# Gate and up biases of the expert blocks held as three bf16 parts and added by one bf16 matmul per half

A Trainium2 kernel in raw Bass, reviewed for correctness before it was run.

## The reference

~~~python
import math
import jax, jax.numpy as jnp
from jax import lax
import numpy as np
D_MODEL = 1024
BATCH = 1
SEQ = 256
DEPTH = 1
C_CONV = D_MODEL
K_CONV = 31
HEAD_DIM = 64
N_HEADS = D_MODEL // HEAD_DIM
N_KV_HEADS = N_HEADS // 8
GROUP = N_HEADS // N_KV_HEADS
WINDOW = 128
Q_BLOCK = 128
N_EXPERTS = 32
TOP_K = 4
D_FF = D_MODEL
SWIGLU_LIMIT = 7.0
SWIGLU_ALPHA = 1.702
MOE_BLOCK = 128
EPS = 1e-5
N_GLU = 2 * C_CONV
N_Q = N_HEADS * HEAD_DIM
N_KV = N_KV_HEADS * HEAD_DIM
N_GATE = 2 * D_MODEL
N_IN = N_GLU + N_Q + 2 * N_KV + N_GATE
kernel_name = "hybrid_conformer_swa_sink_alibi_moe"
def rms_norm(x, g):
    xf = x.astype(jnp.float32)
    y = xf * lax.rsqrt(jnp.mean(xf * xf, axis=-1, keepdims=True) + EPS)
    return (y * g.astype(jnp.float32)).astype(x.dtype)
def layer_norm(x, g, b):
    xf = x.astype(jnp.float32)
    mu = jnp.mean(xf, axis=-1, keepdims=True)
    var = jnp.mean(jnp.square(xf - mu), axis=-1, keepdims=True)
    y = (xf - mu) * lax.rsqrt(var + EPS)
    return (y * g.astype(jnp.float32) + b.astype(jnp.float32)).astype(x.dtype)
def alibi_slopes(n_heads):
    return jnp.asarray([2.0 ** (-8.0 * (i + 1) / n_heads) for i in range(n_heads)], dtype=jnp.float32)
def conformer_conv(a, b, conv_w, conv_b, ln_g, ln_b, w_o, b_o):
    u = a * jax.nn.sigmoid(b)
    u = lax.conv_general_dilated(
        u, conv_w[:, None, :].astype(u.dtype), window_strides=(1,),
        padding=[(K_CONV - 1, 0)], dimension_numbers=("NWC", "WIO", "NWC"),
        feature_group_count=C_CONV) + conv_b
    u = jax.nn.silu(layer_norm(u, ln_g, ln_b))
    return u @ w_o + b_o
def sliding_window_attention(q, k, v, sinks):
    B, T = q.shape[0], q.shape[1]
    nb = T // Q_BLOCK
    qb = q.reshape(B, nb, Q_BLOCK, N_KV_HEADS, GROUP, HEAD_DIM)
    def band(t):
        cur = t.reshape(B, nb, Q_BLOCK, N_KV_HEADS, HEAD_DIM)
        prev = jnp.pad(t, ((0, 0), (Q_BLOCK, 0), (0, 0), (0, 0)))[:, :T]
        prev = prev.reshape(B, nb, Q_BLOCK, N_KV_HEADS, HEAD_DIM)
        return jnp.concatenate([prev, cur], axis=2)
    kb, vb = band(k), band(v)
    scale = 1.0 / math.sqrt(HEAD_DIM)
    s = jnp.einsum("bnqkgd,bnskd->bnkgqs", qb, kb).astype(jnp.float32) * scale
    qi = jnp.arange(Q_BLOCK)[:, None]
    sj = jnp.arange(2 * Q_BLOCK)[None, :]
    dist = (qi + Q_BLOCK - sj).astype(jnp.float32)
    key_pos = jnp.arange(nb)[:, None] * Q_BLOCK - Q_BLOCK + jnp.arange(2 * Q_BLOCK)[None, :]
    valid = ((dist >= 0) & (dist < WINDOW))[None] & (key_pos >= 0)[:, None, :]
    slopes = alibi_slopes(N_HEADS).reshape(N_KV_HEADS, GROUP)
    s = s - slopes[:, :, None, None] * dist
    s = jnp.where(valid[None, :, None, None], s, -jnp.inf)
    sink = sinks.astype(jnp.float32).reshape(N_KV_HEADS, GROUP)[None, None, :, :, None, None]
    m = jnp.maximum(jnp.max(s, axis=-1, keepdims=True), sink)
    p = jnp.exp(s - m)
    p = p / (jnp.sum(p, axis=-1, keepdims=True) + jnp.exp(sink - m))
    o = jnp.einsum("bnkgqs,bnskd->bnqkgd", p.astype(v.dtype), vb)
    return o.reshape(B, T, N_HEADS * HEAD_DIM)
def moe_ffn(h, w_router, b_router, w_gate, b_gate, w_up, b_up, w_down, b_down):
    B, T, D = h.shape
    N = B * T
    hf = h.reshape(N, D)
    logits = (hf @ w_router + b_router).astype(jnp.float32)
    top_v, top_e = lax.top_k(logits, TOP_K)
    top_w = jax.nn.softmax(top_v, axis=-1)
    A = N * TOP_K
    flat_e = top_e.reshape(A)
    flat_tok = jnp.repeat(jnp.arange(N, dtype=jnp.int32), TOP_K)
    flat_w = top_w.reshape(A)
    order = jnp.argsort(flat_e, stable=True)
    sorted_e = flat_e[order]
    counts = jnp.bincount(flat_e, length=N_EXPERTS)
    padded = ((counts + MOE_BLOCK - 1) // MOE_BLOCK) * MOE_BLOCK
    pad_end = jnp.cumsum(padded)
    pad_start = pad_end - padded
    start = jnp.cumsum(counts) - counts
    dest = pad_start[sorted_e] + jnp.arange(A) - start[sorted_e]
    n_blocks = (A + N_EXPERTS * (MOE_BLOCK - 1) + MOE_BLOCK - 1) // MOE_BLOCK
    P = n_blocks * MOE_BLOCK
    row_tok = jnp.zeros((P,), jnp.int32).at[dest].set(flat_tok[order])
    row_w = jnp.zeros((P,), jnp.float32).at[dest].set(flat_w[order])
    block_start = jnp.arange(n_blocks) * MOE_BLOCK
    block_e = jnp.minimum(jnp.sum(block_start[:, None] >= pad_end[None, :], axis=1), N_EXPERTS - 1)
    xb = hf[row_tok].reshape(n_blocks, MOE_BLOCK, D)
    def expert_block(args):
        xblk, e = args
        g = xblk @ w_gate[e] + b_gate[e]
        u = xblk @ w_up[e] + b_up[e]
        g = jnp.minimum(g, SWIGLU_LIMIT)
        u = jnp.clip(u, -SWIGLU_LIMIT, SWIGLU_LIMIT)
        a = (u + 1.0) * (g * jax.nn.sigmoid(SWIGLU_ALPHA * g))
        return a @ w_down[e] + b_down[e]
    yb = lax.map(expert_block, (xb, block_e)).reshape(P, D)
    y = jnp.zeros((N, D), jnp.float32).at[row_tok].add(yb.astype(jnp.float32) * row_w[:, None])
    return y.astype(h.dtype).reshape(B, T, D)
def setup_inputs(seed: int = 0) -> dict:
    key = jax.random.key(seed)
    ks = jax.random.split(key, 26)
    f = jnp.float32
    nrm = lambda k, shape, s: jax.random.normal(k, shape, f) * s
    D, F, E = D_MODEL, D_FF, N_EXPERTS
    return {
        "x": nrm(ks[0], (BATCH, SEQ, D), 1.0),
        "g_mix": 1.0 + nrm(ks[1], (D,), 0.05),
        "w_in": nrm(ks[2], (D, N_IN), D ** -0.5),
        "b_in": nrm(ks[3], (N_IN,), 0.02),
        "conv_w": nrm(ks[4], (K_CONV, C_CONV), K_CONV ** -0.5),
        "conv_b": nrm(ks[5], (C_CONV,), 0.02),
        "conv_ln_g": 1.0 + nrm(ks[6], (C_CONV,), 0.05),
        "conv_ln_b": nrm(ks[7], (C_CONV,), 0.02),
        "w_conv_out": nrm(ks[8], (C_CONV, D), C_CONV ** -0.5),
        "b_conv_out": nrm(ks[9], (D,), 0.02),
        "attn_sinks": nrm(ks[10], (N_HEADS,), 0.5),
        "w_attn_out": nrm(ks[11], (N_Q, D), N_Q ** -0.5),
        "b_attn_out": nrm(ks[12], (D,), 0.02),
        "w_out": nrm(ks[13], (D, D), D ** -0.5),
        "g_ffn": 1.0 + nrm(ks[14], (D,), 0.05),
        "w_router": nrm(ks[15], (D, E), D ** -0.5),
        "b_router": nrm(ks[16], (E,), 0.01),
        "w_gate": nrm(ks[17], (E, D, F), D ** -0.5),
        "b_gate": nrm(ks[18], (E, F), 0.02),
        "w_up": nrm(ks[19], (E, D, F), D ** -0.5),
        "b_up": nrm(ks[20], (E, F), 0.02),
        "w_down": nrm(ks[21], (E, F, D), F ** -0.5),
        "b_down": nrm(ks[22], (E, D), 0.02),
        "g_final": 1.0 + nrm(ks[23], (D,), 0.05),
    }
def reference(x, g_mix, w_in, b_in, conv_w, conv_b, conv_ln_g, conv_ln_b, w_conv_out,
              b_conv_out, attn_sinks, w_attn_out, b_attn_out, w_out, g_ffn, w_router,
              b_router, w_gate, b_gate, w_up, b_up, w_down, b_down, g_final):
    B, T, D = x.shape
    for _ in range(DEPTH):
        h = rms_norm(x, g_mix)
        z = h @ w_in + b_in
        o0 = 0
        glu_a = z[..., o0:o0 + C_CONV]; o0 += C_CONV
        glu_b = z[..., o0:o0 + C_CONV]; o0 += C_CONV
        q = z[..., o0:o0 + N_Q].reshape(B, T, N_HEADS, HEAD_DIM); o0 += N_Q
        k = z[..., o0:o0 + N_KV].reshape(B, T, N_KV_HEADS, HEAD_DIM); o0 += N_KV
        v = z[..., o0:o0 + N_KV].reshape(B, T, N_KV_HEADS, HEAD_DIM); o0 += N_KV
        gate_conv = jax.nn.sigmoid(z[..., o0:o0 + D]); o0 += D
        gate_attn = jax.nn.sigmoid(z[..., o0:o0 + D])
        y_conv = conformer_conv(glu_a, glu_b, conv_w, conv_b, conv_ln_g, conv_ln_b,
                                w_conv_out, b_conv_out)
        y_attn = sliding_window_attention(q, k, v, attn_sinks) @ w_attn_out + b_attn_out
        x = x + (gate_conv * y_conv + gate_attn * y_attn) @ w_out
        x = x + moe_ffn(rms_norm(x, g_ffn), w_router, b_router, w_gate, b_gate,
                        w_up, b_up, w_down, b_down)
    return rms_norm(x, g_final)
_drawn_inputs = setup_inputs
def setup_inputs(seed=0):
    import zlib
    import numpy as np
    out = dict(_drawn_inputs(seed))
    spreads = {}
    factors = {'conv_ln_b': 3.074, 'b_gate': 6.501, 'b_up': 8.0, 'b_down': 6.139}
    for name, (base, spread) in spreads.items():
        noise = np.random.default_rng([zlib.crc32(name.encode()), seed]).standard_normal(out[name].shape)
        drawn = base * np.exp(spread * noise) if base else spread * noise
        out[name] = __import__('jax').numpy.asarray(drawn.astype(out[name].dtype))
    for name, factor in factors.items():
        out[name] = (out[name] * factor).astype(out[name].dtype)
    return out
~~~

## The kernel before

This version passed the check below.

Parts that the change does not touch are left out, as marked.

~~~python
import concourse.bass as bass
from concourse import mybir
from contextlib import ExitStack
P = 128
D = 1024
T = 256
TT = T // P
C = D // P
KTAPS = 31
HD = 64
NH = 16
NE = 32
TOPK = 4
CAP = 64
EPS = 1e-5
LIMIT = 7.0
ALPHA = 1.702
SCALE = HD ** -0.5
SLOPES = [2.0 ** (-8.0 * (h + 1) / NH) for h in range(NH)]
NEG = -1e30
EXTRA = T * TOPK // CAP - 1
PASSES = T // CAP
NBLK = NE + EXTRA
SLOTS = 12
PIECE = 2048
COLS = PIECE // C
KPP = PIECE // D
N_GLU, N_Q, N_KV = 2 * D, D, 2 * 2 * HD
GLU_COLS = [off + COLS * i for i in range(D // COLS) for off in (0, D)]
IN_COLS = GLU_COLS + [N_GLU + COLS * i for i in range((N_Q + N_KV + 2 * D) // COLS)]
NZ = len(IN_COLS)
N_GLUP = len(GLU_COLS)
N_QP = N_Q // COLS
KV_PIECE = N_GLUP + N_QP
GATE0 = KV_PIECE + 1
NO = D // COLS
NW = D // (P * KPP)
# ... lines 38 to 40 left out
FRONT = WOUT0 + NW
EROWS = 4
EPIECE = EROWS * D
EW = D // (P * EROWS)
MPE = 3 * EW
MSLOTS = 10
CYCLE = 5
assert CYCLE * MPE % MSLOTS == 0
VEC = {}
# ... lines 50 to 54 left out
VROWS = _row
def build(nc, t_in, out):
    f32, bf16, i32 = mybir.dt.float32, mybir.dt.bfloat16, mybir.dt.int32
    ALU = mybir.AluOpType
    ACT = mybir.ActivationFunctionType
    X = mybir.AxisListType.X
    ctx = ExitStack()
    with ctx:
        def sb(name, shape, dt=f32):
            return ctx.enter_context(nc.sbuf_tensor(name, shape, dt))
        def sem(name):
            return ctx.enter_context(nc.semaphore(name))
        U_LEN, ATTN_LEN = C * (KTAPS - 1 + T), 9 * 4 * P
# ... lines 68 to 85 left out
        gates = part(GATES0_, 2 * C, T)
        xh = sb("x_normed", [P, TT, D])
        cv = sb("conv_out", [P, C, T])
        kpad = sb("kT_zero_padded", [P, 4, T])
        vT = sb("vT", [P, T])
        v = sb("v_tok", [P, TT, P])
        attn = part(ATTN0_, ATTN_LEN)
        sc = attn[:, 0:6 * 4 * P].rearrange("p (b j s) -> p b j s", b=2, j=4)
        pt = attn[:, 6 * 4 * P:].rearrange("p (k s) -> p k s", k=3)
        vrows = attn[0:VROWS, 0:P]
        cw = attn[:, P:P + C * KTAPS].rearrange("p (c k) -> p c k", c=C)
        sigb = sb("glu_sigmoid", [P, 2, 2, T])
        vecs = sb("vectors", [P, VROWS])
        gfours = sb("g_ffn_by_fours", [P, C])
        rows_d = sb("conv_w_rows_then_biases", [2 * NE, D])
        cwrows = rows_d[0:KTAPS, :]
        ident = sb("ident", [P, P])
        ident4 = sb("four_idents", [P, NE])
        ones = sb("ones", [P, P])
        ones_h = sb("ones_bf16", [P, P], bf16)
        before = sb("strictly_before", [P, P], bf16)
        ndist = sb("minus_distance", [P, 2 * P])
        iota = sb("slot_iota", [P, 2, CAP])
        sinks = sb("sinks", [P, NH])
        brt = sb("b_router", [P, NE])
        wrt = sb("w_router", [P, C, NE])
# ... lines 112 to 116 left out
        sneg = sb("softmax_minus_max", [P, 2, 2, 4])
        ssum = sb("softmax_sum", [P, 2, 2, 4])
        ssnk = sb("softmax_sink", [P, 2, 2, 4])
        sinks8 = sb("sinks_over_scale", [P, NH])
        m8 = sb("top8", [P, TT, 8])
        quota = sb("router_small", [P, 4, TT])
        member_h = sb("member_bf16", [P, TT, NE], bf16)
        wts = sb("weights", [P, TT, NBLK + 1])
        rank = sb("ranks", [P, TT, NBLK + 1])
        ehot = sb("expert_onehot", [2 * NE, NBLK + 1])
        epart = sb("expert_of_partition", [2 * NE, 1])
        nblk_f = sb("n_blocks_f", [P, 2])
        nblk_i = sb("n_blocks", [P, 1], i32)
        eid_i = sb("expert_ids", [P, EXTRA], i32)
        def over(t, off, *dims):
            flat = t[:].rearrange("p a b -> p (a b)") if len(t.shape) == 3 else t[:]
            n = 1
            for d in dims:
                n *= d
            ap = flat[:, off:off + n]
# ... lines 137 to 140 left out
            return ap
        cen = cv
        sq = over(u, 0, C, T)
        glu_work = sigb[:].rearrange("p a b c -> p (a b c)")
        ln_means, ln_stds, ln_rstds, ln_sums = (glu_work[:, k * T:(k + 1) * T] for k in range(4))
        oT = qT
        hfT = cv
        rt = over(kpad, 0, 6 * TT, NE).rearrange("p (k t) e -> p k t e", k=6)
        wT = vT[0:NE, :]
        logits, member, cnt, flag = (over(kpad, 384, TT, NE), over(kpad, 448, TT, NE), over(kpad, 512, NE),
                                     over(kpad, 544, PASSES - 1, NE))
        slots = [part(off, EPIECE) for off in (HT0, 10 * PIECE, ATTN0_, 0, 2 * PIECE, QT0, 4 * PIECE, 6 * PIECE,
                                               8 * PIECE, X0)]
        xT, actT = over(gates, PIECE, 4, 2, CAP), over(gates, PIECE + 512, 4, 2, CAP)
        yb, xg = over(gates, PIECE + 1024, 512), over(gates, PIECE + 1536, 512)
        sig = xg
        gmin, hidden = over(cv, 0, 512), over(cv, 512, 512)
        uclip = hidden
        sel = over(cv, 1024, TT, CAP)
        selw = over(cv, 1152, TT, 2 * CAP)
        swT = over(cv, 1408, TT, P)
        bsel = over(cv, 1664, CAP)
        bdown = glu_work
        bgate, bup = rows_d[0:NE, :], rows_d[NE:2 * NE, :]
        gfin = glu_work
        ysum = xh
        logit_parts = over(kpad, 640, TT, P)
        tab = over(gates, 0, EXTRA, (PASSES - 1) * NE)
        tab2 = over(gates, 1536, EXTRA, (PASSES - 1) * NE)
        rel = over(kpad, 0, PASSES - 1, NE)
        pos, blockno, eids, zero96, enum = (over(kpad, 96, 96), over(kpad, 192, EXTRA), over(kpad, 208, EXTRA),
                                            over(kpad, 224, 96), over(kpad, 320, NE))
        bank = [ctx.enter_context(nc.psum_tensor(f"bank{i}", [P, 512], f32)) for i in range(8)]
        Y = [[bank[2 * t + h] for h in range(2)] for t in range(TT)]
        A, B, G, DN = bank[4], bank[5], bank[6], bank[7]
        ROUTER_BANKS = ((0, 1), (2, 7))
        x_loaded = [sem(f"x_loaded{t}") for t in range(TT)]
        vecs_loaded, small_loaded, k_swapped = sem("vecs_loaded"), sem("small_loaded"), sem("k_swapped")
        gfours_loaded = sem("gfours_loaded")
        bgu_loaded, bdown_loaded, gfin_loaded, out_stored = sem("bgu_loaded"), sem("bdown_loaded"), sem("gfin_loaded"), sem("out_stored")
        moe_full = [sem(f"moe_full{i}") for i in range(MSLOTS)]
        further_full = [sem(f"further_full{i}") for i in range(MPE)]
        slot_full = [sem(f"slot_full{i}") for i in range(SLOTS)]
        piece_done = sem("piece_done")
        consts = sem("consts")
        u_zero, u_ready = sem("u_zero"), sem("u_ready")
        squares, squares_dve, stds = sem("squares"), sem("squares_dve"), sem("stds")
        z_out, gates_on = sem("z_out"), sem("gates_on")
        ln_sq, ln_std, ln_sig = sem("ln_sq"), sem("ln_std"), sem("ln_sig")
        exps, pt_out, ot_out = sem("exps"), sem("pt_out"), sem("ot_out")
        vecsT, cwT, xTp = sem("vecsT"), sem("cwT"), sem("xTp")
        vtr, s_done, pt_done, pv_done, ln_mean, ln_var = (sem("vtr"), sem("s_done"), sem("pt_done"), sem("pv_done"),
                                                          sem("ln_mean"), sem("ln_var"))
        hfT_done, logit_done, rank_done = sem("hfT_done"), sem("logit_done"), sem("rank_done")
        dve = sem("dve_step")
        vecs_out, cw_out, xh_ready, hT_ready, v_out = sem("vecs_out"), sem("cw_out"), sem("xh_ready"), sem("hT_ready"), sem("v_out")
        taps = sem("taps")
        s_masked, p_ready = sem("s_masked"), sem("p_ready")
# ... lines 199 to 211 left out
        y_done, gain_on, ysum_ready, ysum_ready2 = sem("y_done"), sem("gain_on"), sem("ysum_ready"), sem("ysum_ready2")
        def vec(name, c, rows=slice(0, P)):
            return vecs[rows, VEC[name][0] + c:VEC[name][0] + c + 1]
        def by_cols(n):
# ... lines 216 to 236 left out
        def _(sp):
            for t in range(TT):
                sp.dma_start(x[:, t, :], t_in["x"][0, t * P:(t + 1) * P, :]).then_inc(x_loaded[t], 16)
            for name, (row, n) in VEC.items():
                sp.dma_start(vrows[row:row + n, :], t_in[name].rearrange("(c p) -> c p", p=P)).then_inc(vecs_loaded, 16)
            sp.dma_start(cwrows, t_in["conv_w"]).then_inc(vecs_loaded, 16)
            def fetch(n, dst, src):
                if n >= SLOTS:
                    sp.wait_ge(piece_done, n - SLOTS + 1)
                sp.dma_start(dst, src).then_inc(slot_full[n % SLOTS], 16)
            w_in = t_in["w_in"].rearrange("(c p) n -> p c n", p=P)
            for n, col in enumerate(IN_COLS):
# ... lines 249 to 305 left out
        def _(pool):
            own = [0]
            def step(ins):
                own[0] += 1
                ins.then_inc(consts, 1)
                pool.wait_ge(consts, own[0])
            step(pool.memset(ident[:], 0.0))
            step(pool.affine_select(out=ident[:], in_=ident[:], compare_op=ALU.not_equal, fill=1.0, base=0,
# ... lines 314 to 317 left out
            pool.memset(kpad[:], 0.0).then_inc(k_zeroed, 1)
            pool.dma_start(sinks[:], t_in["attn_sinks"].partition_broadcast(P)).then_inc(small_loaded, 16)
            pool.dma_start(brt[:], t_in["b_router"].partition_broadcast(P)).then_inc(small_loaded, 16)
            pool.dma_start(wrt[:], t_in["w_router"].rearrange("(c p) e -> p c e", p=P)).then_inc(small_loaded, 16)
            pool.dma_start(gfours[:].rearrange("p (i k) -> p i k", k=EROWS),
                           t_in["g_ffn"].rearrange("(i p k) -> p i k", p=P, k=EROWS)).then_inc(gfours_loaded, 16)
            step(pool.memset(ones[:], 1.0))
            step(pool.memset(ones_h[:], 1.0))
            step(pool.memset(before[:], 1.0))
            step(pool.affine_select(out=before[:], in_=before[:], compare_op=ALU.is_gt, fill=0.0, base=0,
                                    pattern=[[1, P]], channel_multiplier=-1))
            step(pool.iota(ndist[:], pattern=[[1, 2 * P]], base=-P, channel_multiplier=-1,
                           allow_small_or_imprecise_dtypes=True))
            step(pool.affine_select(out=ndist[:], in_=ndist[:], compare_op=ALU.is_ge, fill=NEG, base=P,
                                    pattern=[[-1, 2 * P]], channel_multiplier=1))
            step(pool.affine_select(out=ndist[:], in_=ndist[:], compare_op=ALU.is_ge, fill=NEG, base=-1,
                                    pattern=[[1, 2 * P]], channel_multiplier=-1))
            step(pool.iota(iota[:], pattern=[[0, 2], [1, CAP]], base=1, channel_multiplier=0,
                           allow_small_or_imprecise_dtypes=True))
            for rows in (slice(0, NE), slice(NE, 2 * NE)):
                step(pool.iota(epart[rows, :], pattern=[[0, 1]], base=0, channel_multiplier=1,
                               allow_small_or_imprecise_dtypes=True))
            step(pool.memset(rank[:], 0.0))
            step(pool.memset(wts[:], 0.0))
            step(pool.memset(ehot[:], 0.0))
            for rows in (slice(0, NE), slice(NE, 2 * NE)):
                step(pool.affine_select(out=ehot[rows, 0:NE], in_=ehot[rows, 0:NE], compare_op=ALU.not_equal, fill=1.0,
                                        base=0, pattern=[[-1, NE]], channel_multiplier=1))
            pool.wait_ge(u_zero, 1)
            for i in range(N_GLUP // 2):
                pool.wait_ge(z_out, 2 * i + 2)
                pool.tensor_tensor(u[:, 2 * i:2 * i + 2, KTAPS - 1:], u[:, 2 * i:2 * i + 2, KTAPS - 1:],
                                   sigb[:, i % 2], ALU.mult).then_inc(u_ready, 1)
            pool.wait_ge(cwT, 1)
            pool.dma_start(bgate, t_in["b_gate"]).then_inc(bgu_loaded, 16)
            pool.dma_start(bup, t_in["b_up"]).then_inc(bgu_loaded, 16)
            pool.wait_ge(silu_ready, 1)
            pool.dma_start(bdown[0:NE, :], t_in["b_down"]).then_inc(bdown_loaded, 16)
            pool.wait_ge(bdown_used, 1)
            pool.dma_start(gfin, t_in["g_final"].partition_broadcast(P)).then_inc(gfin_loaded, 16)
        @block.scalar
        def _(act):
            act.wait_ge(consts, 3)
            act.preload_act_table(ACT.Sqrt)
            for t in range(TT):
                act.wait_ge(x_loaded[t], 16)
                act.activation(xh[:, t, :], x[:, t, :], ACT.Square, accum_out=ss[:, 0, t:t + 1]).then_inc(squares, 1)
                act.wait_ge(squares, t + 1)
                act.activation(std[:, 0, t:t + 1], ss[:, 0, t:t + 1], ACT.Sqrt, scale=1.0 / D, bias=eps[:, 0:1]).then_inc(stds, 1)
            act.wait_ge(vecs_out, 1)
            def evacuate(n, dst, func=ACT.Identity):
                act.wait_ge(piece_done, n + 1)
                for j in range(2):
                    last = act.activation(dst[j], bank[n % 3][:, j * T:(j + 1) * T], func,
                                          bias=vec("b_in", IN_COLS[n] // P + j))
                return last.then_inc(z_out, 1)
            for i in range(N_GLUP // 2):
# ... lines 375 to 390 left out
            act.activation(vT[:], bank[KV_PIECE % 3][:, T:2 * T], ACT.Identity,
                           bias=vec("b_in", IN_COLS[KV_PIECE] // P + 1)).then_inc(z_out, 1)
            act.wait_ge(z_out, KV_PIECE + 1)
            for g in range(2):
# ... lines 395 to 397 left out
            def transposed_probs(q):
                if q >= 1:
                    act.wait_ge(pv_done, q)
                for k in range(3):
                    act.wait_ge(pt_done, 3 * q + k + 1)
                    act.activation(pt[:, k, :], bank[6 + k % 2][:], ACT.Copy).then_inc(pt_out, 1)
            def attention_out(q):
                act.wait_ge(pv_done, q + 1)
# ... lines 406 to 430 left out
            act.wait_ge(ln_var, 1)
            act.activation(ln_stds, bank[3][:, 0:T], ACT.Sqrt, scale=1.0 / D, bias=eps[:, 0:1]).then_inc(ln_std, 1)
            attention_out(1)
            transposed_probs(2)
            act.wait_ge(ln_z, 1)
            act.activation(sq, cen[:], ACT.Sigmoid).then_inc(ln_sig, 1)
            gate_piece(7)
            attention_out(2)
            act.wait_ge(z_out, NZ)
            act.activation(gates[:], gates[:], ACT.Sigmoid).then_inc(gates_on, 1)
            exponentials(3)
            transposed_probs(3)
            attention_out(3)
            act.preload_act_table(ACT.Sqrt)
            for t in range(TT):
                act.wait_ge(xnew_ready, t + 1)
                act.activation(xh[:, t, :], x[:, t, :], ACT.Square, accum_out=ss[:, 1, t:t + 1]).then_inc(squares, 1)
            act.wait_ge(squares, 2 * TT)
            act.activation(std[:, 1, :], ss[:, 1, :], ACT.Sqrt, scale=1.0 / D, bias=eps[:, 0:1]).then_inc(stds, 1)
            act.preload_act_table(ACT.Exp)
            act.wait_ge(rstd_ready, 1)
            for t in range(TT):
                act.activation(by_fours(xh[:, t, :]), in_rows(x[:, t, :]), ACT.Copy, scale=rstd[:, 1, t:t + 1]).then_inc(xh_ready, 1)
            act.wait_ge(le_ready, 1)
            act.activation(rt[:, 4], rt[:, 4], ACT.Exp).then_inc(le_exp, 1)
            def copy_xg(k):
                act.wait_ge(gathered, k + 1)
                act.activation(xg, G[:], ACT.Copy).then_inc(xg_out, 1)
            def moe_block(b, then_gather=True):
                act.wait_ge(gmin_ready, b + 1)
# ... lines 461 to 464 left out
                act.wait_ge(actT_done, b + 1)
                act.activation(actT, A[:].rearrange("p (k h s) -> p k h s", k=4, h=2), ACT.Copy).then_inc(actT_out, 1)
                act.wait_ge(swT_done, b + 2)
                act.activation(swT, B[:, 0:T].rearrange("p (t s) -> p t s", t=TT), ACT.Copy).then_inc(swT_out, 1)
                act.wait_ge(piece_done, b * MPE + (FRONT + 3 * EW))
                act.activation(yb, DN[:], ACT.Copy).then_inc(yb_out, 1)
            copy_xg(0)
            with act.Fori(0, NE - 1) as b:
# ... lines 473 to 481 left out
            def half_scaled(t):
                act.wait_ge(rstd_ready, 2 + t)
                act.wait_ge(gain_on, 2 * t + 1)
                act.activation(ysum[:, t, 512:], ysum[:, t, 512:], ACT.Copy, scale=rstd[:, 0, t:t + 1]).then_inc(ysum_ready2, 1)
            act.preload_act_table(ACT.Sqrt)
            for t in range(TT):
# ... lines 488 to 495 left out
                act.activation(std[:, 0, t:t + 1], ss[:, 2, t:t + 1], ACT.Sqrt, scale=1.0 / D,
                               bias=eps[:, 0:1]).then_inc(stds, 1)
            half_scaled(TT - 1)
        @block.vector
        def _(dv):
# ... lines 501 to 505 left out
            def normed_x(t):
                dv.wait_ge(stds, t + 1)
                step(dv.reciprocal(rstd[:, 0, t:t + 1], std[:, 0, t:t + 1]))
                dv.tensor_scalar(xh[:, t, :], x[:, t, :], rstd[:, 0, t:t + 1], None, ALU.mult).then_inc(xh_ready, 1)
            normed_x(0)
            normed_x(1)
# ... lines 512 to 515 left out
            for t in range(TT):
                for i in range(2):
                    dv.wait_ge(xTp, 2 * t + i + 1)
                    dv.tensor_tensor(hT[:, 4 * i:4 * i + 4, t * P:(t + 1) * P],
                                     bank[2 * t + i][:].rearrange("p (c s) -> p c s", c=4),
                                     vecs[:, g0 + 4 * i:g0 + 4 * i + 4].unsqueeze(2).to_broadcast([P, 4, P]),
                                     ALU.mult).then_inc(hT_ready, 1)
            dv.wait_ge(consts, 2)
            dv.reduce_sum(ident4[:], ident[:].rearrange("p (g e) -> p e g", e=NE), axis=X).then_inc(ident4_ready, 1)
            cb = VEC["conv_b"][0]
            dv.wait_ge(cwT, 1)
            dv.tensor_copy(cw, bank[7][:, 0:C * KTAPS].rearrange("p (c k) -> p c k", c=C)).then_inc(cw_out, 1)
            dv.wait_ge(small_loaded, 48)
            step(dv.tensor_scalar(sinks8[:], sinks[:], 1.0 / SCALE, None, ALU.mult))
            dv.wait_ge(cw_out, 1)
            with dv.Fori(0, C // 2) as i:
                dv.wait_ge(u_ready, i + 1)
# ... lines 533 to 544 left out
            def mask_and_max(q):
                heads = slice(4 * q, 4 * q + 4)
                dv.wait_ge(s_done, q + 1)
                if q == 0:
                    dv.wait_ge(consts, 10)
                if q >= 2:
                    dv.wait_ge(pt_done, 3 * (q - 1))
# ... lines 552 to 583 left out
            def further_blocks():
                NP = PASSES - 1
# ... lines 586 to 599 left out
                step(dv.tensor_tensor(tab, pos.unsqueeze(1).to_broadcast([P, EXTRA, NP * NE]),
                                      blockno.unsqueeze(2).to_broadcast([P, EXTRA, NP * NE]), ALU.is_equal))
                step(dv.tensor_tensor(tab, tab, ff.unsqueeze(1).to_broadcast([P, EXTRA, NP * NE]), ALU.mult))
                def picked(dst, values):
                    step(dv.tensor_tensor(tab2, tab, values.unsqueeze(1).to_broadcast([P, EXTRA, NP * NE]), ALU.mult))
                    step(dv.reduce_sum(dst, tab2, axis=X))
                relf = rel.rearrange("p a b -> p (a b)")
                for t in range(TT):
                    for k in range(NP):
                        last = dv.tensor_scalar(rel[:, k, :], rank[:, t, 0:NE], -float(CAP * (k + 1)), None, ALU.add)
                    step(last)
                    picked(rank[:, t, NE:NBLK], relf)
                    for k in range(NP):
                        last = dv.tensor_copy(rel[:, k, :], wts[:, t, 0:NE])
                    step(last)
                    picked(wts[:, t, NE:NBLK], relf)
                for k in range(NP):
                    last = dv.tensor_copy(rel[:, k, :], enum)
                step(last)
                picked(eids, relf)
                step(dv.tensor_scalar(ehot[:, NE:NBLK], eids[0:2 * NE, :], epart[:, 0:1], None, ALU.is_equal))
                dv.tensor_copy(eid_i[:], eids).then_inc(ov_ready, 1)
            dv.wait_ge(vtr, 1)
            dv.tensor_copy(v[:], bank[6][:, 0:T].rearrange("p (t c) -> p t c", t=TT)).then_inc(v_out, 1)
            mask_and_max(0)
            dv.reduce_sum(ln_sums, cv[:].rearrange("p c t -> p t c"), axis=X).then_inc(sums_ready, 1)
            divide(0)
            dv.wait_ge(ln_mean, 1)
            dv.tensor_scalar(ln_means, bank[3][:, 0:T], 1.0 / D, None, ALU.mult).then_inc(mean_out, 1)
            dv.wait_ge(mean_out, 1)
            dv.tensor_tensor(cen[:], cv[:], ln_means.unsqueeze(1).to_broadcast([P, C, T]), ALU.subtract).then_inc(ln_cen, 1)
            mask_and_max(1)
            dv.wait_ge(ln_sq, 1)
# ... lines 633 to 637 left out
            step(dv.reciprocal(ln_rstds, ln_stds))
            step(dv.tensor_tensor(cen[:], cen[:], ln_rstds.unsqueeze(1).to_broadcast([P, C, T]), ALU.mult))
            for c in range(C):
                last = dv.tensor_scalar(cen[:, c, :], cen[:, c, :], vec("conv_ln_g", c), vec("conv_ln_b", c), ALU.mult, ALU.add)
            last.then_inc(ln_z, 1)
            dv.wait_ge(ln_sig, 1)
            dv.tensor_tensor(cen[:], cen[:], sq, ALU.mult).then_inc(silu_ready, 1)
            mask_and_max(3)
            out_piece(0, 0)
            divide(3)
            for i in range(1, NO):
                out_piece(0, i)
            for i in range(NO):
                out_piece(1, i)
                dv.wait_ge(y_out, NO + i + 1)
                dv.tensor_tensor(gates[:, C + 2 * i:C + 2 * i + 2, :], gates[:, 2 * i:2 * i + 2, :],
                                 gates[:, C + 2 * i:C + 2 * i + 2, :], ALU.add).then_inc(mixed_ready, 1)
            g1 = VEC["g_ffn"][0]
            for t in range(TT):
                for h in range(2):
                    if t == 0 or h == 0:
                        dv.wait_ge(residual_done, t + 1)
                    else:
                        dv.wait_ge(piece_done, FRONT)
                    last = dv.tensor_tensor(x[:, t, h * 512:(h + 1) * 512], x[:, t, h * 512:(h + 1) * 512],
                                            bank[3 + 2 * t + h][:], ALU.add)
                last.then_inc(xnew_ready, 1)
                for i in range(2):
                    dv.wait_ge(hfT_done, 2 * t + i + 1)
                    dv.tensor_tensor(hfT[:, 4 * i:4 * i + 4, t * P:(t + 1) * P],
                                     bank[ROUTER_BANKS[t][i]][:].rearrange("p (c s) -> p c s", c=4),
                                     vecs[:, g1 + 4 * i:g1 + 4 * i + 4].unsqueeze(2).to_broadcast([P, 4, P]),
                                     ALU.mult).then_inc(hfT_ready, 1)
                dv.wait_ge(parts_done, t + 1)
                dv.tensor_copy(logit_parts[:, t, :], bank[3][:, t * P:(t + 1) * P]).then_inc(parts_out, 1)
# ... lines 673 to 677 left out
            for t in range(TT):
                last = dv.scalar_tensor_tensor(L[:, t, :], bank[3][:, T + t * NE:T + (t + 1) * NE], rstd[:, 1, t:t + 1],
                                               brt[:], ALU.mult, ALU.add)
            last.then_inc(logits_out, 1)
            dv.wait_ge(logits_out, 1)
            dv.max(m8[:, 0, :], L[:, 0, :])
            step(dv.max(m8[:, 1, :], L[:, 1, :]))
            dv.tensor_tensor(le, L, m8[:, :, 0:1].to_broadcast([P, TT, NE]), ALU.subtract).then_inc(le_ready, 1)
            fourth = m8[:, :, TOPK - 1:TOPK].to_broadcast([P, TT, NE])
            dv.tensor_tensor(eq, L, fourth, ALU.is_equal)
            step(dv.tensor_tensor(gt, L, fourth, ALU.is_gt))
            for t in range(TT):
                step(dv.tensor_tensor_scan(cum[:, t, :], eq[:, t, :], eq[:, t, :], 0.0, ALU.add, ALU.max))
            step(dv.reduce_sum(quota[:, 0, :], gt, axis=X))
            step(dv.tensor_tensor(cum, cum, quota[:, 0, :].unsqueeze(2).to_broadcast([P, TT, NE]), ALU.add))
            step(dv.scalar_tensor_tensor(tmp, cum, float(TOPK), eq, ALU.is_le, ALU.mult))
            step(dv.tensor_tensor(member, gt, tmp, ALU.add))
            dv.tensor_copy(member_h[:], member).then_inc(member_ready, 1)
            dv.wait_ge(consts, 18)
            dv.wait_ge(rank_done, 1)
            step(dv.scalar_tensor_tensor(rank[:, :, 0:NE], bank[4][:, 0:TT * NE].rearrange("p (t e) -> p t e", t=TT), 1.0,
                                         member, ALU.add, ALU.mult))
            def select(b):
                if not isinstance(b, int) or b > 0:
                    dv.wait_ge(gathered, b)
                for t in range(TT):
                    last = dv.tensor_scalar(sel[:, t, :], iota[:, 0, :], rank[:, t, bass.ds(b, 1)], None, ALU.is_equal)
                last.then_inc(sel_ready, 1)
            def tokensT(b):
                dv.wait_ge(xT_done, b + 1)
                dv.tensor_scalar(bsel[0:2 * NE, :], ones[0:2 * NE, 0:CAP], ehot[:, bass.ds(b, 1)], None, ALU.mult)
                ge = gfours[:].rearrange("p (h k) -> p k h", h=2).unsqueeze(3).to_broadcast([P, 4, 2, CAP])
                dv.tensor_tensor(xT, G[:].rearrange("p (k h s) -> p k h s", k=4, h=2), ge, ALU.mult).then_inc(xT_ready, 1)
            def moe_block(b, then_gather=True):
                if then_gather:
                    select(b + 1)
                dv.wait_ge(swT_done, b + 1)
                for t in range(TT):
                    last = dv.tensor_scalar(selw[:, t, :], iota[:].rearrange("p a s -> p (a s)"), rank[:, t, bass.ds(b, 1)],
                                            wts[:, t, bass.ds(b, 1)], ALU.is_equal, ALU.mult)
                last.then_inc(selw_ready, 1)
                dv.wait_ge(piece_done, b * MPE + (FRONT + EW))
                dv.tensor_scalar(by_fours(gmin), in_rows(A[:]), LIMIT, None, ALU.min).then_inc(gmin_ready, 1)
                dv.wait_ge(sig_ready, b + 1)
                dv.tensor_tensor(gmin, gmin, sig, ALU.mult).then_inc(act_steps, 1)
                dv.wait_ge(piece_done, b * MPE + (FRONT + 2 * EW))
                dv.tensor_scalar(by_fours(uclip), in_rows(B[:]), LIMIT, -LIMIT, ALU.min, ALU.max).then_inc(act_steps, 1)
                dv.wait_ge(act_steps, 2 * b + 2)
                dv.scalar_tensor_tensor(hidden, uclip, 1.0, gmin, ALU.add, ALU.mult).then_inc(act_ready, 1)
                if then_gather:
                    tokensT(b + 1)
# ... lines 729 to 734 left out
            dv.tensor_tensor(wts[:, :, 0:NE], le, quota[:, 2, :].unsqueeze(2).to_broadcast([P, TT, NE]),
                             ALU.mult).then_inc(weights_ready, 1)
            dv.wait_ge(cnt_out, 1)
            for k in range(1, PASSES):
# ... lines 739 to 741 left out
            step(dv.reduce_sum(nblk_f[:, 0:1], flag.rearrange("p a b -> p (a b)"), axis=X))
            dv.tensor_scalar(nblk_i[:], nblk_f[:, 0:1], float(NE), None, ALU.add).then_inc(n_ready, 1)
            tokensT(0)
            dv.wait_ge(swT_done, 1)
# ... lines 746 to 758 left out
            for t in range(TT):
                dv.wait_ge(y_done, t + 1)
                for h in (1, 0):
                    if h == 0:
                        dv.wait_ge(squares, 2 * TT + 2 * t + 1)
                    cols = slice(h * 512, (h + 1) * 512)
                    dv.tensor_tensor(ysum[:, t, cols], Y[t][h][:], gfin[:, cols], ALU.mult).then_inc(gain_on, 1)
                dv.wait_ge(squares, 2 * TT + 2 * t + 2)
                dv.tensor_tensor(ss[:, 2, t:t + 1], ss[:, 2, t:t + 1], ss[:, 3, t:t + 1], ALU.add).then_inc(squares_dve, 1)
# ... lines 768 to 770 left out
                dv.wait_ge(gain_on, 2 * t + 2)
                dv.tensor_scalar(ysum[:, t, 0:512], ysum[:, t, 0:512], rstd[:, 0, t:t + 1], None, ALU.mult).then_inc(ysum_ready, 1)
        @block.tensor
        def _(pe):
            pe.wait_ge(consts, 2)
            def to_columns(src, t, banks, ready, done):
                pe.wait_ge(ready, t + 1)
# ... lines 778 to 841 left out
            def sum_over_partitions(k, masked, done):
                pe.wait_ge(sums_ready, k + 1)
                pe.wait_ge(s_masked, masked)
                pe.matmul(bank[3][:, 0:T], ones[:], ln_sums, start=True, stop=True).then_inc(done, 1)
            for n in range(GATE0 + 1):
                project(n, hT)
# ... lines 848 to 856 left out
            scores(1)
            pe.wait_ge(cw_out, 1)
            pe.wait_ge(v_out, 1)
            turn_probs(0)
# ... lines 861 to 928 left out
            pe.matmul(bank[4][:, 2 * NE:3 * NE], ones_h[:], member_h[:, 0, :], start=True, stop=False)
            pe.matmul(bank[4][:, 2 * NE:3 * NE], ones_h[:], member_h[:, 1, :], start=False, stop=True).then_inc(rank_done, 1)
            def gather(k):
                pe.wait_ge(sel_ready, k + 1)
# ... lines 933 to 942 left out
            def scatter(ends=False):
                for t in range(TT):
                    for h in range(2):
                        rows = slice(h * CAP, (h + 1) * CAP)
                        last = pe.matmul(Y[t][h][:], swT[rows, t, :], yb[rows, :], start=False, stop=ends)
                    if ends:
                        last.then_inc(y_done, 1)
            def product(dst, first, piece, lhs, bias):
                for i in range(EW):
                    j = first + i
                    w = piece(j)
                    for k in range(EROWS):
                        for h in range(2):
                            last = pe.matmul(dst[h * CAP:(h + 1) * CAP, :], lhs(EROWS * i + k), w[:, k, h * 512:(h + 1) * 512],
                                             start=(i == 0 and k == 0), stop=(i == EW - 1 and k == EROWS - 1))
                    last.then_inc(piece_done, 1)
                    if i == 0 and bias is not None:
                        rows = slice(0, NE) if bias is bgate else slice(NE, 2 * NE)
                        for h in range(2):
                            pe.matmul(dst[h * CAP:(h + 1) * CAP, :], bsel[rows, :], bias[:, h * 512:(h + 1) * 512],
                                      start=False, stop=False)
            def start_y():
                pe.wait_ge(wT_out, 1)
                pe.wait_ge(bdown_loaded, 16)
                for t in range(TT):
                    for h in range(2):
                        last = pe.matmul(Y[t][h][:], wT[:, t * P:(t + 1) * P], bdown[0:NE, h * 512:(h + 1) * 512],
                                         start=False, stop=False)
                last.then_inc(bdown_used, 1)
# ... lines 972 to 982 left out
            def moe_block(b, piece):
# ... lines 984 to 1009 left out
                pe.wait_ge(actT_out, b + 1)
                product(DN, 2 * EW, piece, lambda c: actT[:, c % 4, c // 4, :], None)
            pe.wait_ge(xh_ready, 2 * TT)
            gather(0)
            tokensT(0)
            pe.wait_ge(weights_ready, 1)
            for t in range(TT):
                last = pe.transpose(bank[5][0:NE, t * P:(t + 1) * P], wts[:, t, 0:NE], ident[:])
            last.then_inc(swT_done, 1)
            pe.wait_ge(bgu_loaded, 32)
            blocks(pe, lambda b, r, cycle: moe_block(b, piece_of_cycle(r, cycle)))
            pe.wait_ge(n_ready, 1)
            n_blocks = pe.value_load(nblk_i[0:1, 0:1], min_val=NE, max_val=NBLK)
            with pe.If(NE < n_blocks):
                gather(NE)
                tokensT(NE)
                with pe.Fori(NE, NBLK) as b:
                    with pe.If(b < n_blocks):
                        moe_block(b, piece_of_further(b - NE))
# ... lines 1029 to 1031 left out
_ORDER = ["x", "g_mix", "w_in", "b_in", "conv_w", "conv_b", "conv_ln_g", "conv_ln_b", "w_conv_out", "b_conv_out",
          "attn_sinks", "w_attn_out", "b_attn_out", "w_out", "g_ffn", "w_router", "b_router", "w_gate", "b_gate",
          "w_up", "b_up", "w_down", "b_down", "g_final"]
def kernel(**inputs):
    import numpy as np
# ... lines 1037 to 1040 left out
    for name in _ORDER:
        a = np.ascontiguousarray(inputs[name])
        arrays[f"in_{name}"] = a
        aps[name] = nc.dram_tensor(f"in_{name}", a.shape, mybir.dt.from_np(a.dtype), kind="ExternalInput").ap()
    out = nc.dram_tensor("out_y", (1, T, D), mybir.dt.float32, kind="ExternalOutput").ap()
# ... lines 1046 to 1049 left out
~~~

## The change

The gate and up biases used to enter each expert block through fp32 matmuls over 32 partitions. This version cuts each bias into three bf16 parts on partitions 0-31, 32-63 and 64-95, where each part is the rounding of what the earlier parts leave. A bf16 one-hot selector over 96 partitions then adds all three parts in one bf16 matmul per half, with close to fp32 accuracy and less TensorE work. ScalarE does the rounding and VectorE the subtraction, with `xh` as staging while it is idle.

~~~diff
--- before.py
+++ after.py
@@ -12,8 +12,9 @@
 NE = 32
 TOPK = 4
 CAP = 64
 EPS = 1e-5
+PARTS = 3
 LIMIT = 7.0
 ALPHA = 1.702
 SCALE = HD ** -0.5
 SLOPES = [2.0 ** (-8.0 * (h + 1) / NH) for h in range(NH)]
@@ -96,10 +97,11 @@
         cw = attn[:, P:P + C * KTAPS].rearrange("p (c k) -> p c k", c=C)
         sigb = sb("glu_sigmoid", [P, 2, 2, T])
         vecs = sb("vectors", [P, VROWS])
         gfours = sb("g_ffn_by_fours", [P, C])
-        rows_d = sb("conv_w_rows_then_biases", [2 * NE, D])
+        rows_d = sb("conv_w_rows_then_biases", [PARTS * NE, D])
         cwrows = rows_d[0:KTAPS, :]
+        bias_h = rows_d[:].bitcast(bf16)
         ident = sb("ident", [P, P])
         ident4 = sb("four_idents", [P, NE])
         ones = sb("ones", [P, P])
         ones_h = sb("ones_bf16", [P, P], bf16)
@@ -122,10 +124,11 @@
         quota = sb("router_small", [P, 4, TT])
         member_h = sb("member_bf16", [P, TT, NE], bf16)
         wts = sb("weights", [P, TT, NBLK + 1])
         rank = sb("ranks", [P, TT, NBLK + 1])
-        ehot = sb("expert_onehot", [2 * NE, NBLK + 1])
-        epart = sb("expert_of_partition", [2 * NE, 1])
+        ehot = sb("expert_onehot", [PARTS * NE, NBLK + 1])
+        epart = sb("expert_of_partition", [PARTS * NE, 1])
+        bsel = sb("bias_selector", [PARTS * NE, CAP], bf16)
         nblk_f = sb("n_blocks_f", [P, 2])
         nblk_i = sb("n_blocks", [P, 1], i32)
         eid_i = sb("expert_ids", [P, EXTRA], i32)
         def over(t, off, *dims):
@@ -158,11 +161,11 @@
         uclip = hidden
         sel = over(cv, 1024, TT, CAP)
         selw = over(cv, 1152, TT, 2 * CAP)
         swT = over(cv, 1408, TT, P)
-        bsel = over(cv, 1664, CAP)
         bdown = glu_work
-        bgate, bup = rows_d[0:NE, :], rows_d[NE:2 * NE, :]
+        bgate, bup = bias_h[:, 0:D], bias_h[:, D:2 * D]
+        bias_rest = over(xh, 0, 2 * D)[0:PARTS * NE, :]
         gfin = glu_work
         ysum = xh
         logit_parts = over(kpad, 640, TT, P)
         tab = over(gates, 0, EXTRA, (PASSES - 1) * NE)
@@ -181,9 +184,9 @@
         moe_full = [sem(f"moe_full{i}") for i in range(MSLOTS)]
         further_full = [sem(f"further_full{i}") for i in range(MPE)]
         slot_full = [sem(f"slot_full{i}") for i in range(SLOTS)]
         piece_done = sem("piece_done")
-        consts = sem("consts")
+        consts, bias_cut, bias_left = sem("consts"), sem("bias_cut"), sem("bias_left")
         u_zero, u_ready = sem("u_zero"), sem("u_ready")
         squares, squares_dve, stds = sem("squares"), sem("squares_dve"), sem("stds")
         z_out, gates_on = sem("z_out"), sem("gates_on")
         ln_sq, ln_std, ln_sig = sem("ln_sq"), sem("ln_std"), sem("ln_sig")
@@ -333,25 +336,26 @@
             step(pool.affine_select(out=ndist[:], in_=ndist[:], compare_op=ALU.is_ge, fill=NEG, base=-1,
                                     pattern=[[1, 2 * P]], channel_multiplier=-1))
             step(pool.iota(iota[:], pattern=[[0, 2], [1, CAP]], base=1, channel_multiplier=0,
                            allow_small_or_imprecise_dtypes=True))
-            for rows in (slice(0, NE), slice(NE, 2 * NE)):
+            for rows in (slice(0, NE), slice(NE, 2 * NE), slice(2 * NE, 3 * NE)):
                 step(pool.iota(epart[rows, :], pattern=[[0, 1]], base=0, channel_multiplier=1,
                                allow_small_or_imprecise_dtypes=True))
             step(pool.memset(rank[:], 0.0))
             step(pool.memset(wts[:], 0.0))
             step(pool.memset(ehot[:], 0.0))
-            for rows in (slice(0, NE), slice(NE, 2 * NE)):
+            for rows in (slice(0, NE), slice(NE, 2 * NE), slice(2 * NE, 3 * NE)):
                 step(pool.affine_select(out=ehot[rows, 0:NE], in_=ehot[rows, 0:NE], compare_op=ALU.not_equal, fill=1.0,
                                         base=0, pattern=[[-1, NE]], channel_multiplier=1))
             pool.wait_ge(u_zero, 1)
             for i in range(N_GLUP // 2):
                 pool.wait_ge(z_out, 2 * i + 2)
                 pool.tensor_tensor(u[:, 2 * i:2 * i + 2, KTAPS - 1:], u[:, 2 * i:2 * i + 2, KTAPS - 1:],
                                    sigb[:, i % 2], ALU.mult).then_inc(u_ready, 1)
             pool.wait_ge(cwT, 1)
-            pool.dma_start(bgate, t_in["b_gate"]).then_inc(bgu_loaded, 16)
-            pool.dma_start(bup, t_in["b_up"]).then_inc(bgu_loaded, 16)
+            for i, name in enumerate(("b_gate", "b_up")):
+                for k in range(PARTS):
+                    pool.dma_start(bias_rest[k * NE:(k + 1) * NE, i * D:(i + 1) * D], t_in[name]).then_inc(bgu_loaded, 16)
             pool.wait_ge(silu_ready, 1)
             pool.dma_start(bdown[0:NE, :], t_in["b_down"]).then_inc(bdown_loaded, 16)
             pool.wait_ge(bdown_used, 1)
             pool.dma_start(gfin, t_in["g_final"].partition_broadcast(P)).then_inc(gfin_loaded, 16)
@@ -440,8 +444,17 @@
             act.activation(gates[:], gates[:], ACT.Sigmoid).then_inc(gates_on, 1)
             exponentials(3)
             transposed_probs(3)
             attention_out(3)
+            act.wait_ge(cw_out, 1)
+            act.wait_ge(bgu_loaded, 32 * PARTS)
+            act.activation(bias_h, bias_rest, ACT.Copy).then_inc(bias_cut, 1)
+            for k in range(1, PARTS):
+                act.wait_ge(bias_left, k)
+                for p in range(k, PARTS):
+                    rows = slice(p * NE, (p + 1) * NE)
+                    last = act.activation(bias_h[rows, :], bias_rest[rows, :], ACT.Copy)
+                last.then_inc(bias_cut, 1)
             act.preload_act_table(ACT.Sqrt)
             for t in range(TT):
                 act.wait_ge(xnew_ready, t + 1)
                 act.activation(xh[:, t, :], x[:, t, :], ACT.Square, accum_out=ss[:, 1, t:t + 1]).then_inc(squares, 1)
@@ -616,9 +629,9 @@
                 for k in range(NP):
                     last = dv.tensor_copy(rel[:, k, :], enum)
                 step(last)
                 picked(eids, relf)
-                step(dv.tensor_scalar(ehot[:, NE:NBLK], eids[0:2 * NE, :], epart[:, 0:1], None, ALU.is_equal))
+                step(dv.tensor_scalar(ehot[:, NE:NBLK], eids[0:PARTS * NE, :], epart[:, 0:1], None, ALU.is_equal))
                 dv.tensor_copy(eid_i[:], eids).then_inc(ov_ready, 1)
             dv.wait_ge(vtr, 1)
             dv.tensor_copy(v[:], bank[6][:, 0:T].rearrange("p (t c) -> p t c", t=TT)).then_inc(v_out, 1)
             mask_and_max(0)
@@ -646,13 +659,21 @@
             out_piece(0, 0)
             divide(3)
             for i in range(1, NO):
                 out_piece(0, i)
+            def bias_less(k):
+                dv.wait_ge(bias_cut, k)
+                for p in range(k, PARTS):
+                    rows = slice(p * NE, (p + 1) * NE)
+                    last = dv.tensor_tensor(bias_rest[rows, :], bias_rest[rows, :], bias_h[rows, :], ALU.subtract)
+                last.then_inc(bias_left, 1)
             for i in range(NO):
                 out_piece(1, i)
                 dv.wait_ge(y_out, NO + i + 1)
                 dv.tensor_tensor(gates[:, C + 2 * i:C + 2 * i + 2, :], gates[:, 2 * i:2 * i + 2, :],
                                  gates[:, C + 2 * i:C + 2 * i + 2, :], ALU.add).then_inc(mixed_ready, 1)
+                if 1 <= i < PARTS:
+                    bias_less(i)
             g1 = VEC["g_ffn"][0]
             for t in range(TT):
                 for h in range(2):
                     if t == 0 or h == 0:
@@ -692,9 +713,9 @@
             step(dv.tensor_tensor(cum, cum, quota[:, 0, :].unsqueeze(2).to_broadcast([P, TT, NE]), ALU.add))
             step(dv.scalar_tensor_tensor(tmp, cum, float(TOPK), eq, ALU.is_le, ALU.mult))
             step(dv.tensor_tensor(member, gt, tmp, ALU.add))
             dv.tensor_copy(member_h[:], member).then_inc(member_ready, 1)
-            dv.wait_ge(consts, 18)
+            dv.wait_ge(consts, 20)
             dv.wait_ge(rank_done, 1)
             step(dv.scalar_tensor_tensor(rank[:, :, 0:NE], bank[4][:, 0:TT * NE].rearrange("p (t e) -> p t e", t=TT), 1.0,
                                          member, ALU.add, ALU.mult))
             def select(b):
@@ -704,9 +725,9 @@
                     last = dv.tensor_scalar(sel[:, t, :], iota[:, 0, :], rank[:, t, bass.ds(b, 1)], None, ALU.is_equal)
                 last.then_inc(sel_ready, 1)
             def tokensT(b):
                 dv.wait_ge(xT_done, b + 1)
-                dv.tensor_scalar(bsel[0:2 * NE, :], ones[0:2 * NE, 0:CAP], ehot[:, bass.ds(b, 1)], None, ALU.mult)
+                dv.tensor_scalar(bsel[:], ones_h[0:PARTS * NE, 0:CAP], ehot[:, bass.ds(b, 1)], None, ALU.mult)
                 ge = gfours[:].rearrange("p (h k) -> p k h", h=2).unsqueeze(3).to_broadcast([P, 4, 2, CAP])
                 dv.tensor_tensor(xT, G[:].rearrange("p (k h s) -> p k h s", k=4, h=2), ge, ALU.mult).then_inc(xT_ready, 1)
             def moe_block(b, then_gather=True):
                 if then_gather:
@@ -956,11 +977,10 @@
                             last = pe.matmul(dst[h * CAP:(h + 1) * CAP, :], lhs(EROWS * i + k), w[:, k, h * 512:(h + 1) * 512],
                                              start=(i == 0 and k == 0), stop=(i == EW - 1 and k == EROWS - 1))
                     last.then_inc(piece_done, 1)
                     if i == 0 and bias is not None:
-                        rows = slice(0, NE) if bias is bgate else slice(NE, 2 * NE)
                         for h in range(2):
-                            pe.matmul(dst[h * CAP:(h + 1) * CAP, :], bsel[rows, :], bias[:, h * 512:(h + 1) * 512],
+                            pe.matmul(dst[h * CAP:(h + 1) * CAP, :], bsel[:], bias[:, h * 512:(h + 1) * 512],
                                       start=False, stop=False)
             def start_y():
                 pe.wait_ge(wT_out, 1)
                 pe.wait_ge(bdown_loaded, 16)
@@ -1015,9 +1035,9 @@
             pe.wait_ge(weights_ready, 1)
             for t in range(TT):
                 last = pe.transpose(bank[5][0:NE, t * P:(t + 1) * P], wts[:, t, 0:NE], ident[:])
             last.then_inc(swT_done, 1)
-            pe.wait_ge(bgu_loaded, 32)
+            pe.wait_ge(bias_cut, PARTS)
             blocks(pe, lambda b, r, cycle: moe_block(b, piece_of_cycle(r, cycle)))
             pe.wait_ge(n_ready, 1)
             n_blocks = pe.value_load(nblk_i[0:1, 0:1], min_val=NE, max_val=NBLK)
             with pe.If(NE < n_blocks):
~~~

## The check

The check is the build for the chip, then a run in the instruction-level simulator with its race detector on. The run must end, and the outputs must be finite and agree with the reference within bounds. The ways it can end:

A. it passes
B. a data race: two accesses to the same memory (SBUF, PSUM or DRAM) that nothing orders, a PSUM bank conflict among them
C. a semaphore race: a wait that different increments can meet, or an increment or clear that is not ordered with a wait and can change what the wait sees
D. deadlock or hang: instructions wait on each other for ever, whether the build finds the cycle, the simulator stops, or the run times out
E. NaN or inf turns up in an output or on the way
F. wrong values: finite, but they differ from the reference by more than the check allows
G. a read of memory that was never written or still holds another tile's data, or an access out of bounds
H. the build refuses the kernel: no space, an operand or instruction that the hardware rules do not allow, or a check of the builder such as low-precision accumulation
I. the chip stops the program with an error

## The review, before the run

**Staging in `xh`.** Six GpSimd DMAs now write all of `xh[0:96]`.
- The old readers are the PE transposes into `hT`.
- GpSimd has already passed `pool.wait_ge(z_out, 2 * i + 2)`. That follows `piece_done`, hence a projection from `hT`, hence those transposes, so the `cwT` wait is not the only guard.
- The next shown writer is the ScalarE Square into `xh[:, t, :]`. Before it, ScalarE passes `bias_left` 2, so both VectorE subtractions are finished.
- The last ScalarE copy reads `bias_rest[64:96]`, and the Square later overwrites it. Only ScalarE's program order separates them, a write after a read on one in-order engine, with `xnew_ready` waited between. This should hold.

**`rows_d` as `bias_h`.** The convolution rows are read by the PE transposes behind `cwT`. VectorE waits for `cwT` before it signals `cw_out`, and ScalarE waits `cw_out` 1 before overwriting. No later writer is shown.

**Counts.**
- `bgu_loaded`: 2 names × 3 parts × 16 = 96, and ScalarE waits `32 * PARTS` = 96. Every byte of `[96, 2048]` is loaded.
- `bias_cut`: 1 for the full copy, then 1 each for k = 1 and 2, making 3. VectorE waits 1 and 2; PE waits 3.
- `bias_left`: two increments. NO = 4, so `1 <= i < PARTS` runs `bias_less(1)` and `bias_less(2)`.
- `consts`: `ndist` still ends at 10. After it come iota 11, epart 12-14, rank 15, wts 16, ehot memset 17 and selects 18-20. The wait of 20 is right.

**Deadlock.** VectorE reaches `bias_less(1)` after `out_piece(1, 1)`, which needs the complete attention output, so ScalarE has passed `attention_out(3)`. ScalarE then needs only the DMAs, `cw_out` and `bias_left`. `bias_left` 1 needs only `bias_cut` 1, and the second round repeats this. GpSimd issues the DMAs before it blocks on `silu_ready`. There is no cycle.

**Arithmetic of the split.**
- Rows 0-31 keep bf16(b).
- Rows 32-63 subtract once and hold the rounding of the remainder.
- Rows 64-95 subtract twice, each time what `bias_h` held in those same rows, and end with the third part.
- Three 8-bit significands cover nearly all of fp32. The one-hot products are exact and PSUM adds in fp32, so the values should match.

**Selector.** `ehot` carries the same one-hot in three 32-row groups, and `eids[0:PARTS * NE, :]` extends it to the further blocks. `bsel` is written before the `xT_ready` increment. It is rewritten for block b+1 only after `piece_done` reaches `b * MPE + (FRONT + 2 * EW)`. With EW = 2, each bias matmul precedes its product's second increment, so both reads of `bsel` are done. `bsel` no longer shares `cv`.

**Hardware rules.**
- Both matmul operands are bf16, with K = 96 from partition 0 and M = 64 into partitions 0 or 64. Each output is 512 fp32 columns, one bank.
- `start=False` after the first product adds to written columns.
- Slices start at partitions 0, 32 and 64, 32 rows each, and the subtraction's SBUF inputs start in one quadrant.
- `tensor_tensor` mixes fp32 and bf16 inputs, which VectorE converts to fp32. No reduction writes bf16.
- Copy belongs to every ScalarE table set, according to the Trainium skill's page "ScalarE: Activation LUTs".

**Space.** More rows in `rows_d`, `ehot` and `epart` cost no bytes per partition. The separate `bsel` adds 128 bytes. The layout is crowded, but that is a small step.

**Least trusted place.** `rows_d[:].bitcast(bf16)` must double the free length from 1024 to 2048; otherwise the copy and the `bias_h[:, D:2 * D]` slice fail while building. Next is the `xh` handover, since the omitted lines could hold a user of `xh` in that window. The named users give no sign of one.

Chances: A 83%, B 5%, C 1%, D 2%, E 1%, F 2%, G 1%, H 4%, I 1%.

Forecast: A.

## The result

The version failed with a data race.

~~~text
RaceCondition: Single-core race (core 0)
WRITE(x_normed) without proper synchronization with prior op READ(x_normed) which is Activation instruction #113, but this WRITE is only synchronized with Activation instructions through #112.
Prior Instruction I-735 : ACT Activation wait:S[bias_left]>=2 out=[dt.bfloat16@conv_w_rows_then_biases_set+131072:[[2048, 32], [1, 2048]]] in=[dt.float32@x_normed_set+131072:[[2048, 32], [1, 2048]], 0, 1, 0] func=ActivationFunctionType.Copy  update:S[bias_cut]++1
Current Instruction I-738 : ACT Activation wait:S[xnew_ready]>=1 out=[dt.float32@x_normed_set:[[2048, 128], [1, 1024]], dt.float32@sums_of_squares_set+2:[[8, 128], [1, 1]]] in=[dt.float32@arena_set+24576:[[43760, 128], [1, 1024]], 0, 1, 0] func=ActivationFunctionType.Square  update:S[squares]++1
~~~

## The repair

A later version passed the same check. Against the failing version:

~~~diff
--- before.py
+++ after.py
@@ -449,18 +449,19 @@
             act.wait_ge(bgu_loaded, 32 * PARTS)
             act.activation(bias_h, bias_rest, ACT.Copy).then_inc(bias_cut, 1)
             for k in range(1, PARTS):
                 act.wait_ge(bias_left, k)
                 for p in range(k, PARTS):
                     rows = slice(p * NE, (p + 1) * NE)
                     last = act.activation(bias_h[rows, :], bias_rest[rows, :], ACT.Copy)
                 last.then_inc(bias_cut, 1)
             act.preload_act_table(ACT.Sqrt)
+            act.wait_ge(bias_cut, PARTS)
             for t in range(TT):
                 act.wait_ge(xnew_ready, t + 1)
                 act.activation(xh[:, t, :], x[:, t, :], ACT.Square, accum_out=ss[:, 1, t:t + 1]).then_inc(squares, 1)
             act.wait_ge(squares, 2 * TT)
             act.activation(std[:, 1, :], ss[:, 1, :], ACT.Sqrt, scale=1.0 / D, bias=eps[:, 0:1]).then_inc(stds, 1)
             act.preload_act_table(ACT.Exp)
             act.wait_ge(rstd_ready, 1)
             for t in range(TT):
                 act.activation(by_fours(xh[:, t, :]), in_rows(x[:, t, :]), ACT.Copy, scale=rstd[:, 1, t:t + 1]).then_inc(xh_ready, 1)
~~~

## Why

**The pair the tool names.** The prior instruction waits `S[bias_left]>=2` and reads `dt.float32@x_normed_set+131072:[[2048, 32], [1, 2048]]`. A partition of `xh` holds TT × D = 2048 elements, and 131072 / 2048 = 64, so it reads partitions 64 to 95. That is the copy in `for k in range(1, PARTS):` with k = 2 and p = 2, the only copy of that trip.

The current instruction waits `S[xnew_ready]>=1` and writes 128 partitions by 1024 columns from the start of `x_normed`. That is `act.activation(xh[:, t, :], x[:, t, :], ACT.Square, ...)` with t = 0. The two share partitions 64 to 95, columns 0 to 1023, because `bias_rest` is laid over `xh`. This is a write after a read, both on ScalarE.

**What orders the two.** ScalarE issues four staging copies:
- the full copy, which raises `bias_cut` to 1;
- k = 1, p = 1, with no increment;
- k = 1, p = 2, which raises `bias_cut` to 2;
- k = 2, p = 2, which raises `bias_cut` to 3.

If the last is #113, the one before it is #112.

The Square's only new condition is `act.wait_ge(xnew_ready, t + 1)`. VectorE raises `xnew_ready`. The latest thing VectorE has learnt about these copies is `dv.wait_ge(bias_cut, k)` in `bias_less(2)`, which waits for 2. That means completion through #112. It then subtracts and raises `bias_left` to 2, and that increment is what lets #113 start. So #113 starts after VectorE's last look at `bias_cut`, and `xnew_ready` can say nothing about it. This is the message: "only synchronized with Activation instructions through #112".

The third increment of `bias_cut` has one waiter, `pe.wait_ge(bias_cut, PARTS)` on TensorE. That wait stands after `pe.wait_ge(xh_ready, 2 * TT)`. The two increments of `xh_ready` that ScalarE adds come after both Squares, so TensorE's wait cannot order them either. The detector does not take ScalarE's program order here as proof that the earlier instruction has finished. The kernel elsewhere waits on its own increments, as in `act.wait_ge(squares, t + 1)` between the Square and the Sqrt.

The earlier copies are covered. VectorE saw `bias_cut` at 1 and then 2 before `bias_left` 2, and ScalarE waits for `bias_left` 2 before the last copy.

**The repair.** One line is added after the table preload and before the Squares: `act.wait_ge(bias_cut, PARTS)`. `bias_cut` is raised only by ScalarE, three times, so the value 3 is reached only when #113 has completed. It stands before the loop over `t`, so it also covers the Square for t = 1, which writes columns 1024 to 2047 that #113 reads too. It cannot deadlock, because everything it waits for was issued earlier on ScalarE and needs nothing later.

This is a real ordering on completion, not a way to quiet the check. The repair has no other line, and the later version passed the same check. So the layout, the bitcast, the selector, the semaphore totals and the three-part arithmetic were not at fault.

**Not settled.** No run shows wrong values from this overlap. The tool reports a missing order, not a corrupted bias.

## On a chip

Nothing shown settles this. The Trainium skill's page "TensorE: Matmul & The Clock Gate" calls ScalarE's queue strict FIFO, and by the code the Square also waits for later VectorE and TensorE work, so harm looks unlikely. But in the failing version no line before the Square waits for the last copy to finish, and the measured same-engine stale-data cases on the page "VectorE: DVE Perf Modes" are reads after writes, not this write after a read.

## The review in hindsight

The review found the exact pair and dismissed it: "Only ScalarE's program order separates them, a write after a read on one in-order engine, with `xnew_ready` waited between. This should hold." It assumed that issue order on one engine counts as completion, and named `xnew_ready` in support, though that semaphore carries no news of the last copy.

Its own counts held the answer: "VectorE waits 1 and 2; PE waits 3." VectorE, which raises `xnew_ready`, does not wait for the third increment, and TensorE's wait stands after `pe.wait_ge(xh_ready, 2 * TT)`, which itself needs the Squares. The kernel's habit of waiting on its own increments, as in `act.wait_ge(squares, t + 1)`, showed that program order alone was not trusted there, for a read after a write.

The least-trusted section did list the `xh` handover, but looked for an unseen user instead of the two that are printed. The remaining checks of counts, deadlock and arithmetic agree with the repaired version passing.

## What to carry to other kernels

When a buffer is borrowed as staging and handed back on the same engine, find the last access of the loan and name the wait that proves it complete before the next write. Program order on one engine did not satisfy this race detector, even for a write after a read. In a ping-pong between two engines, the last step may have no answering wait: compare the highest semaphore value with the value that each waiter on the path actually waits for. Here a wait by the engine on its own final increment closed the gap.
